# A change to a kernel

A Trainium2 kernel in Tile. Each change is traced through the code before it is run; then its result is given, and at the end why.

## The inputs

From the reference program:

~~~python
D_MODEL = 2048
BATCH = 1
SEQ = 512
DEPTH = 1
HEAD_DIM = 64
RWKV_WIDTH = 3 * D_MODEL // 8
POOL_WIDTH = D_MODEL // 4
SB_WIDTH = D_MODEL - RWKV_WIDTH - POOL_WIDTH
D_MIX = RWKV_WIDTH + POOL_WIDTH + SB_WIDTH
RWKV_HEADS = RWKV_WIDTH // HEAD_DIM
SB_HEADS = SB_WIDTH // HEAD_DIM
DECAY_RANK = 64
ICLR_RANK = 64
POOL_WINDOWS = (2, 4, 8, 16)
POOL_GROUPS = len(POOL_WINDOWS)
POOL_GROUP_WIDTH = POOL_WIDTH // POOL_GROUPS
SB_BLOCK = 128
RMS_EPS = 1e-6
GN_EPS = 64e-5
A_COLS = 4 * RWKV_WIDTH + DECAY_RANK + ICLR_RANK
B_COLS = 2 * POOL_WIDTH
C_COLS = 4 * SB_WIDTH
IN_COLS = A_COLS + B_COLS + C_COLS
kernel_name = "hymba_rwkv7_pool_stickbreak"
_first_inputs = setup_inputs
_narrow_inputs = setup_inputs
~~~

The reference program's inputs, by name, type and shape:

~~~text
x: float32 [1, 512, 2048]
norm_g: float32 [1, 2048]
w_in: float32 [1, 2048, 7296]
mu_a: float32 [1, 3200]
w_up: float32 [1, 64, 768]
w0: float32 [1, 768]
a_up: float32 [1, 64, 768]
a0: float32 [1, 768]
k_k: float32 [1, 768]
k_a: float32 [1, 768]
r_k: float32 [1, 12, 64]
gn_g: float32 [1, 768]
gn_b: float32 [1, 768]
pool_w: float32 [1, 4, 128, 128]
pool_scale: float32 [1, 512]
qn_g: float32 [1, 64]
kn_g: float32 [1, 64]
w_out: float32 [1, 2048, 2048]
~~~

## The kernel

This version passes the check below. Lines that stand in the diff are not repeated here, as marked.

~~~python
import math
from contextlib import ExitStack
import concourse.bass as bass
import concourse.tile as tile
from concourse import mybir
from concourse._compat import with_exitstack
F32 = mybir.dt.float32
F32R = mybir.dt.float32r
AF = mybir.ActivationFunctionType
ALU = mybir.AluOpType
P = 128
D = 2048
T = 512
HD = 64
C = 64
NC_ = T // C
KT = D // P
NPAIR = 6
NPOOL = 4
WINDOWS = (2, 4, 8, 16)
RMS_EPS = 1e-6
GN_EPS = 64e-5
V_G = 0
V_MU = 16
V_W0 = 41
V_A0 = 47
V_KK = 53
V_KA = 59
V_RK = 65
V_GNG = 71
V_GNB = 77
V_PS = 83
V_QN = 87
V_KN = 88
NV = 89
K_ID = 0
K_ONE = 128
K_STRICT = 256
K_INCL = 320
# ... lines 40 to 46 stand in the diff
        tiles += [("k", p), ("r", p), ("v", p), ("ga", p)]
        tiles += [("cq", p), ("ck", p), ("cv", p), ("cg", p)]
    for g in range(NPOOL):
        tiles += [("pu", g), ("pg", g)]
    return tiles
def tile_column(kind, i):
    rw, dec, pool = 768, 64, 512
    a_cols = 4 * rw + 2 * dec
    base = {
        "r": 0, "k": rw, "v": 2 * rw, "ga": 3 * rw, "wdad": 4 * rw,
        "pu": a_cols, "pg": a_cols + pool,
        "cq": a_cols + 2 * pool, "ck": a_cols + 2 * pool + rw,
        "cv": a_cols + 2 * pool + 2 * rw, "cg": a_cols + 2 * pool + 3 * rw,
    }[kind]
    return base + i * P
TILES = tile_order()
TILE_INDEX = {t: n for n, t in enumerate(TILES)}
MU_TILES = [t for t in TILES if t[0] in ("wdad", "k", "r", "v", "ga")]
MU_INDEX = {t: n for n, t in enumerate(MU_TILES)}
Y_TILE = {("a", i): i for i in range(6)} | {("b", i): 6 + i for i in range(4)} | {("c", i): 10 + i for i in range(6)}
@with_exitstack
def hybrid_trunk_kernel(ctx: ExitStack, tc: tile.TileContext, x, xT, w_in, w_out, vecs, consts, up_w, pool_w, out, tap=None):
    nc = tc.nc
    pe, dve, act, pool = nc.tensor, nc.vector, nc.scalar, nc.gpsimd
    cp = ctx.enter_context(tc.tile_pool(name="cp", bufs=1))
    hp = ctx.enter_context(tc.tile_pool(name="hp", bufs=1))
    wp = ctx.enter_context(tc.tile_pool(name="wp", bufs=2))
# ... lines 74 to 80 stand in the diff
    def name(s):
        uid[0] += 1
        return f"{s}_{uid[0]}"
    TW = T + 16
    def tmp(s="t", cols=T):
        return tp.tile([P, TW], F32, tag="t", name=name(s))[:, 0:cols]
# ... lines 87 to 93 stand in the diff
        return bank("c", 3, s)
    vec = cp.tile([P, NV], F32, name="vec")
    nc.sync.dma_start(out=vec, in_=vecs)
    kon = cp.tile([P, NK], F32, name="kon")
    ident = kon[:, K_ID:K_ID + P]
    bone = kon[:, K_ONE:K_ONE + P]
    strict = kon[:, K_STRICT:K_STRICT + C]
    incl = kon[:, K_INCL:K_INCL + C]
    unit = kon[:, K_UNIT:K_UNIT + 1]
    upw = cp.tile([P, 768], F32, name="upw")
    ones_c = cp.tile([P, P], F32, name="ones_c")
    dve.memset(ones_c, 1.0 / D)
    bmean = cp.tile([P, P], F32, name="bmean")
    biases = cp.tile([P, 4], F32, name="biases")
    for i, b in enumerate((RMS_EPS, GN_EPS, -0.5, 0.0)):
        dve.memset(biases[:, i:i + 1], b)
    eps_rms, eps_gn, neg_half = biases[:, 0:1], biases[:, 1:2], biases[:, 2:3]
    nvec = cp.tile([P, 14], F32, name="nvec")
    def load_constants():
        nc.sync.dma_start(out=kon, in_=consts)
        nc.sync.dma_start(out=upw, in_=up_w)
        dve.tensor_scalar(bmean, bone, 1.0 / HD, None, ALU.mult)
        dve.tensor_scalar(nvec[:, 0:12], vec[:, V_W0:V_W0 + 12], -1.0, None, ALU.mult)
        dve.tensor_scalar(nvec[:, 12:13], vec[:, V_QN:V_QN + 1], HD ** -0.5, None, ALU.mult)
    hh = [hp.tile([P, T], F32R, tag=f"hh{k}", name=f"hh{k}") for k in range(KT)]
    hl = [hp.tile([P, T], F32R, tag=f"hl{k}", name=f"hl{k}") for k in range(KT)]
    rstd = cp.tile([P, T], F32, name="rstd")
    ssum = [None]
    def load_h(k):
        xk = tmp("xk")
        nc.sync.dma_start(out=xk, in_=xT[k])
        g = vec[:, V_G + k:V_G + k + 1]
        act.activation(hh[k], xk, AF.Copy, scale=g)
        dve.scalar_tensor_tensor(hl[k], xk, g, hh[k].bitcast(F32), ALU.mult, ALU.subtract)
        if ssum[0] is None:
            ssum[0] = tmp("ssum")
            act.activation(ssum[0], xk, AF.Square)
        else:
# ... lines 132 to 142 stand in the diff
        return y0, t
    def emit_rstd():
        ms = gb("ms")
# ... lines 146 to 154 stand in the diff
        act.copy(out=wh, in_=raw)
# ... lines 156 to 168 stand in the diff
    fetched = {}
    def fetch(i):
        if i < len(stream) and i not in fetched:
            with tc.high_priority():
                fetched[i] = split_weights(stream[i])
    def weights(i):
        fetch(i)
        fetch(i + 1)
        return fetched.pop(i)
# ... lines 178 to 189 stand in the diff
        pool.memset(u[:, 0:1], 0.0)
# ... lines 191 to 197 stand in the diff
        e = tmp("e")
        if bias is None:
            act.activation(e, src, AF.Exp, scale=-1.0)
        else:
            act.activation(e, src, AF.Exp, scale=-1.0, bias=bias)
        pool.tensor_scalar(e, e, 1e18, None, ALU.min)
        act.activation(e, e, AF.Ln, bias=1.0)
        if post is None:
            act.activation(e, e, AF.Exp, scale=-1.0)
        else:
            act.activation(e, e, AF.Exp, scale=-1.0, bias=post)
        return e
    yt = {}
    def ytile(branch, i):
        n = Y_TILE[(branch, i)]
        yt[n] = yp.tile([P, T], F32, tag=f"y{n}", name=f"y{n}")
        return yt[n]
    def scratch(slot, s):
        return yp.tile([P, T], F32, tag=f"y{6 + slot}", name=name(s))
    def silu_into(dst, src):
# ... lines 218 to 232 stand in the diff
            dve.tensor_tensor_scan(c[:, cj], unit.to_broadcast([P, C]), lam[:, cj], 0.0, ALU.mult, ALU.add)
        e = tmp("E", NC_ * (C + 1)).rearrange("p (c t) -> p c t", c=NC_)
        pool.memset(e[:, :, 0:1], 1.0)
        c3 = c.rearrange("p (c t) -> p c t", t=C)
        act.activation(e[:, :, 1:], c3, AF.Exp, scale=-1.0)
        ei = lam
        act.activation(ei, c, AF.Exp)
# ... lines 240 to 300 stand in the diff
        s2v = s2.rearrange("(c h b) s t -> s c h b t", h=2, b=2)
        for h in range(2):
# ... lines 303 to 310 stand in the diff
            prv = pr[0:32, :j * m].rearrange("p (s t) -> p s t", t=m)
# ... lines 312 to 438 stand in the diff
                act.activation(n, zz, AF.Abs)
                act.activation(n, n, AF.Exp, scale=-1.0)
                act.activation(n, n, AF.Ln, bias=1.0)
                dve.scalar_tensor_tensor(n, zz, 0.0, n, ALU.max, ALU.add)
                d0 = segs[0][0] * P
                nd = len(segs)
                pat = [[0, nd], [-1, P]] if nd > 1 else [[-1, P]]
                diag = lambda t: t[:, d0:d0 + nd * P].rearrange("p (a t) -> p a t", a=nd) if nd > 1 else t[:, d0:d0 + P]
                pool.affine_select(out=diag(n), in_=diag(n), pattern=pat, compare_op=ALU.is_gt, fill=0.0, base=0, channel_multiplier=1)
                w = ap.tile([P, 512], F32, tag="w", bufs=4, name=name("w"))
                w = w[:, 0:width]
                for i, off in segs:
                    sg = slice(off, off + (i + 1) * P)
                    dve.tensor_tensor_scan(w[:, sg][:, ::-1], unit.to_broadcast([P, (i + 1) * P]), n[:, sg][:, ::-1], 0.0, ALU.mult, ALU.add)
                dve.tensor_tensor(w, zz, w, ALU.subtract)
                pool.affine_select(out=diag(w), in_=diag(w), pattern=pat, compare_op=ALU.is_gt, fill=-1e5, base=0, channel_multiplier=1)
                act.activation(w, w, AF.Exp)
# ... lines 456 to 461 stand in the diff
            for js, width in (((0,), 512), ((1, 3), 512), ((2,), 256)):
                tps = cb("wT")
                o2 = 0
# ... lines 465 to 490 stand in the diff
            nxt = tmp("psum", 16 + T)
            pool.memset(nxt[:, 0:16], 0.0)
            dve.tensor_tensor(nxt[:, 16:], cur[:, 16:], cur[:, 16 - span:16 + T - span], ALU.add)
            cur = nxt
            span *= 2
        d = tmp("pd")
        dve.scalar_tensor_tensor(d, cur[:, 16:], 1.0 / win, u[:, 16:], ALU.mult, ALU.subtract)
# ... lines 498 to 544 stand in the diff
        for tb in range(4):
            tag, bufs = tags[used % 8]
# ... lines 547 to 564 stand in the diff
    x = np.ascontiguousarray(f["x"][0])
    xT = np.ascontiguousarray(x.T).reshape(KT, P, T)
    w = f["w_in"][0]
    w_in = np.empty((len(TILES), P, KT, P), w.dtype)
    for n, (kind, i) in enumerate(TILES):
        c0 = tile_column(kind, i)
        w_in[n] = w[:, c0:c0 + P].reshape(KT, P, P).transpose(1, 0, 2)
    w_in = w_in.reshape(len(TILES), P, KT * P)
    order = list(range(6)) + list(range(10, 16)) + list(range(6, 10))
    wo = f["w_out"][0].reshape(KT, P, 4, 512)[order]
    w_out = np.ascontiguousarray(wo.reshape(KT // 2, 2, P, 4, 512).transpose(3, 0, 2, 1, 4)).reshape(4, KT // 2, P, 1024)
    vecs = np.zeros((P, NV), x.dtype)
    def put(at, v):
        v = np.asarray(v).reshape(-1, P)
        vecs[:, at:at + v.shape[0]] = v.T
    put(V_G, f["norm_g"][0])
    for n, (kind, i) in enumerate(MU_TILES):
        c0 = tile_column(kind, i)
        put(V_MU + n, f["mu_a"][0][c0:c0 + P])
    put(V_W0, f["w0"][0])
    put(V_A0, f["a0"][0])
    put(V_KK, f["k_k"][0])
    put(V_KA, f["k_a"][0])
    put(V_RK, f["r_k"][0])
    put(V_GNG, f["gn_g"][0])
    put(V_GNB, f["gn_b"][0])
    put(V_PS, f["pool_scale"][0])
    put(V_QN, np.tile(f["qn_g"][0], 2))
    put(V_KN, np.tile(f["kn_g"][0], 2))
    consts = np.zeros((P, NK), np.float32)
    i = np.arange(P)
    consts[:, K_ID:K_ID + P] = np.eye(P)
    consts[:, K_ONE:K_ONE + P] = (i[:, None] // HD) == (i[None, :] // HD)
    t = np.arange(C)
    consts[:, K_STRICT:K_STRICT + C] = (i[:, None] % C) < t[None, :]
    consts[:, K_INCL:K_INCL + C] = (i[:, None] % C) <= t[None, :]
    for g, win in enumerate(WINDOWS):
        consts[:, K_ICNT + 16 * g:K_ICNT + 16 * g + 16] = 1.0 / np.minimum(np.arange(1, 17), win)
    consts[:, K_UNIT] = 1.0
    up_w = np.concatenate([f["w_up"][0], f["a_up"][0]], axis=0)
    return {
        "x": x, "xT": xT, "w_in": w_in, "w_out": w_out, "vecs": vecs, "consts": consts,
        "up_w": np.ascontiguousarray(up_w), "pool_w": np.ascontiguousarray(f["pool_w"][0]),
    }
def kernel(**inputs):
    import numpy as np
    import concourse.bacc as bacc
    from concourse.bass_utils import run_bass_kernel_spmd
    arrays = _pack(inputs)
    nc = bacc.Bacc("TRN2", target_bir_lowering=False, num_devices=1)
    args = {}
    for n, a in arrays.items():
        args[n] = nc.dram_tensor(f"in_{n}", a.shape, mybir.dt.from_np(a.dtype), kind="ExternalInput").ap()
    out = nc.dram_tensor("out_0", (T, D), F32, kind="ExternalOutput").ap()
    with tile.TileContext(nc) as tc:
        hybrid_trunk_kernel(tc, *args.values(), out)
    r = run_bass_kernel_spmd(nc, [{f"in_{n}": a for n, a in arrays.items()}], core_ids=[0])
    return np.asarray(r.results[0]["out_0"]).reshape(1, T, D)
~~~

## The check

Each version is built for the chip and then run in the instruction-level simulator with its race detector on. The run must end, and the outputs must be finite and agree with the reference within bounds. A version can fail by a data race, a semaphore race, a deadlock, NaN or inf, wrong values, a read of memory that it has not written, or a refusal by the build. The simulator fills memory that was never written with NaN and refuses most reads of bytes that still belong to an earlier tile. Tile gives a tile its slot at its first write; tiles of one tag take their slots in the order in which the code first writes them, while other ready work may be reordered; a deadlock over slots is found when the kernel is built. The race detector takes semaphore waits and drains, with what follows from them, as order. Queue order serves between TensorE's matmuls and transposes, except in the row-tile case below; on another engine it does not order a compute instruction's write after an earlier compute instruction's read, whatever the distance. It also counts as data races, when nothing orders them, two engines on one PSUM bank and 32-partition quadrant, reads included; two matmuls from different row tiles of one tiling mode into one bank and quadrant; and two Pool instructions in which different Q7 cores both read or both write the same 16 partitions, the cores being counted from each operand's start partition. A wait on an engine's compute instruction covers its earlier compute instructions. Most reads of SBUF or PSUM bytes last written under another tensor's name are refused, padding included.

## Change 1, to the kernel above

~~~diff
--- before.py
+++ after.py
@@ -40,7 +40,8 @@
 K_ICNT = 384
 K_UNIT = 448
 NK = 449
-TILE_WDAD = 0
+NFIRST = 3
+HOP = 0.7
 def tile_order():
     tiles = [("wdad", 0)]
     for p in range(NPAIR):
@@ -74,7 +75,7 @@
     yp = ctx.enter_context(tc.tile_pool(name="yp", bufs=1))
     rp = ctx.enter_context(tc.tile_pool(name="rp", bufs=1))
     ap = ctx.enter_context(tc.tile_pool(name="ap", bufs=1))
-    tp = ctx.enter_context(tc.tile_pool(name="tp", bufs=13))
+    tp = ctx.enter_context(tc.tile_pool(name="tp", bufs=15))
     dr = ctx.enter_context(tc.tile_pool(name="dr", bufs=2, space=bass.MemoryType.DRAM))
     ps = ctx.enter_context(tc.tile_pool(name="ps", bufs=1, space=bass.MemoryType.PSUM))
     uid = [0]
@@ -87,7 +88,7 @@
     def bank(tag, bufs, s):
         return ps.tile([P, 512], F32, tag=tag, bufs=bufs, name=name(s))
     def pj():
-        return bank("pj", 3, "pj")
+        return bank("pj", 2, "pj")
     def gb(s="g"):
         return bank("g", 2, s)
     def cb(s="c"):
@@ -132,11 +133,11 @@
             sq = tmp("sq")
             act.activation(sq, xk, AF.Square)
             pool.tensor_tensor(ssum[0], ssum[0], sq, ALU.add)
-    def newton_rsqrt(ms, eps, bias):
+    def newton_rsqrt(ms, eps, bias, t=None):
         y0 = tmp("y0")
         act.activation(y0, ms, AF.Ln, bias=bias)
         act.activation(y0, y0, AF.Exp, scale=-0.5)
-        t = tmp("nt")
+        t = tmp("nt") if t is None else t
         dve.tensor_tensor(t, y0, y0, ALU.mult)
         dve.scalar_tensor_tensor(t, ms, eps, t, ALU.add, ALU.mult)
         dve.tensor_scalar(t, t, -0.5, 1.5, ALU.mult, ALU.add)
@@ -146,9 +147,40 @@
         pe.matmul(ms, ones_c, ssum[0], start=True, stop=True)
         y0, t = newton_rsqrt(ms, RMS_EPS, eps_rms)
         dve.tensor_tensor(rstd, y0, t, ALU.mult)
+    now = [0.0]
+    tasks = []
+    def mm(o, lhsT, rhs, start=True, stop=True):
+        pe.matmul(o, lhsT, rhs, start=start, stop=stop)
+        n = 1
+        for e in rhs.shape[1:]:
+            n *= e
+        now[0] += max(64, n) * (1 if rhs.dtype == F32R else 4) / 2400.0
+    def transpose(o, src):
+        pe.transpose(o, src, ident)
+        now[0] += 0.06
+    def spawn(gen):
+        tasks.append([gen, 0.0, False])
+    def pump(force=False):
+        again = True
+        while again:
+            again = False
+            for t in list(tasks):
+                if t[1] <= now[0] or force:
+                    try:
+                        d = next(t[0])
+                    except StopIteration:
+                        tasks.remove(t)
+                        continue
+                    if d is None:
+                        t[1] = now[0] + 0.01
+                        blocked = True
+                    else:
+                        t[1] = now[0] + d
+                        again = again or force
+    got = {}
     HK = KT // 2
     def split_weights(src):
-        raw = wp.tile([P, HK * P], F32, tag="raw", bufs=3, name=name("raw"))
+        raw = wp.tile([P, HK * P], F32, tag="raw", bufs=2, name=name("raw"))
         nc.sync.dma_start(out=raw, in_=src)
         wh = wp.tile([P, HK * P], F32R, tag="wh", name=name("wh"))
         wl = wp.tile([P, HK * P], F32R, tag="wl", name=name("wl"))
@@ -156,13 +188,14 @@
         dve.tensor_tensor(wl, raw, wh.bitcast(F32), ALU.subtract)
         return wh, wl
     def three(out_ps, ah, al, bh, bl, first, last):
-        pe.matmul(out_ps, ah, bh, start=first, stop=False)
-        pe.matmul(out_ps, ah, bl, start=False, stop=False)
-        pe.matmul(out_ps, al, bh, start=False, stop=last)
+        mm(out_ps, ah, bh, first, False)
+        mm(out_ps, ah, bl, False, False)
+        mm(out_ps, al, bh, False, last)
     stream = []
-    for n in range(len(TILES)):
+    for n in range(NFIRST, len(TILES)):
         for half in range(2):
             stream.append(w_in[n, :, half * HK * P:(half + 1) * HK * P])
+    first_out = len(stream)
     for n in range(4):
         for kk in range(KT // 2):
             stream.append(w_out[n, kk])
@@ -178,12 +211,17 @@
     def project(n):
         o = pj()
         for half in range(2):
-            wh, wl = weights(2 * n + half)
+            wh, wl = weights(2 * (n - NFIRST) + half)
             for j in range(HK):
                 k = half * HK + j
                 sl = slice(j * P, (j + 1) * P)
                 three(o, wh[:, sl], wl[:, sl], hh[k], hl[k], k == 0, k == KT - 1)
+                pump()
         return o
+    def scaled(o):
+        u = tmp("u")
+        dve.tensor_tensor(u, o, rstd, ALU.mult)
+        return u
     def shifted(o, n, dst=None):
         mu = vec[:, V_MU + MU_INDEX[TILES[n]]:V_MU + MU_INDEX[TILES[n]] + 1]
         u = tmp("u", T + 1)
@@ -191,7 +229,7 @@
         dve.tensor_tensor(u[:, 1:], o, rstd, ALU.mult)
         d = tmp("d")
         pool.tensor_tensor(d, u[:, :T], u[:, 1:], ALU.subtract)
-        s = dst if dst is not None else tmp("s")
+        s = dst if dst is not None else d
         dve.scalar_tensor_tensor(s, d, mu, u[:, 1:], ALU.mult, ALU.add)
         return s
     def sigmoid(src, bias=None, post=None):
@@ -218,15 +256,30 @@
         s = sigmoid(src)
         pool.tensor_tensor(dst, src, s, ALU.mult)
     wa = cp.tile([P, T], F32, name="wa")
-    def rwkv_prepare(p, n0):
+    lo, hi = slice(0, HD), slice(HD, P)
+    quad = ((0, lo, hi), (1, hi, lo))
+    B = 32
+    def rwkv(p):
         col = lambda v: vec[:, v + p:v + p + 1]
-        ks = shifted(project(n0), n0)
+        while ("k", p) not in got:
+            yield None
+        ks = got.pop(("k", p))
         dec = gb("dec")
-        pe.matmul(dec, upw[0:HD, p * P:(p + 1) * P], wa[0:HD, :], start=True, stop=True)
+        mm(dec, upw[0:HD, p * P:(p + 1) * P], wa[0:HD, :])
         lam = sigmoid(dec, bias=nvec[:, p:p + 1], post=neg_half)
+        yield 0.5
         av = gb("av")
-        pe.matmul(av, upw[HD:P, p * P:(p + 1) * P], wa[HD:P, :], start=True, stop=True)
+        mm(av, upw[HD:P, p * P:(p + 1) * P], wa[HD:P, :])
         a = sigmoid(av, bias=nvec[:, 6 + p:7 + p])
+        sq = tmp("sq")
+        act.activation(sq, ks, AF.Square, scale=col(V_KK))
+        yield 3.0
+        ss = gb("ss")
+        mm(ss, bone, sq)
+        rn = sq
+        dve.tensor_scalar(rn, ss, 1e-24, None, ALU.max)
+        act.activation(rn, rn, AF.Ln)
+        act.activation(rn, rn, AF.Exp, scale=-0.5)
         c = tmp("c")
         for j in range(NC_):
             cj = slice(j * C, (j + 1) * C)
@@ -240,61 +293,53 @@
         ei3 = ei.rearrange("p (c t) -> p c t", t=C)
         ec = rp.tile([P, NC_], F32, tag="ec", name=name("ec"))
         pool.tensor_copy(out=ec, in_=e[:, :, C])
-        sq = c
-        act.activation(sq, ks, AF.Square, scale=col(V_KK))
-        ss = gb("ss")
-        pe.matmul(ss, bone, sq, start=True, stop=True)
-        rn = tmp("rn")
-        dve.tensor_scalar(rn, ss, 1e-24, None, ALU.max)
-        act.activation(rn, rn, AF.Ln)
-        act.activation(rn, rn, AF.Exp, scale=-0.5)
+        yield 1.5
         kkn = rn
         dve.scalar_tensor_tensor(kkn, ks, col(V_KK), rn, ALU.mult, ALU.mult)
         kk3 = kkn.rearrange("p (c t) -> p c t", t=C)
-        ba = tmp("ba")
+        ba = c
         dve.tensor_tensor(ba, kkn, a, ALU.mult)
         ba3 = ba.rearrange("p (c t) -> p c t", t=C)
         kp = a
         dve.tensor_scalar(a, a, 1.0, col(V_KA), ALU.subtract, ALU.mult)
         dve.scalar_tensor_tensor(kp, a, 1.0, ks, ALU.add, ALU.mult)
         kp3 = kp.rearrange("p (c t) -> p c t", t=C)
+        while p > 0 and not done.get(("rwkv", p - 1)):
+            yield None
+        yield 0.5
         bk = rp.tile([P, NC_, 2, C], F32, tag="bk", name=name("bk"))
         amr = rp.tile([P, NC_, 3, C], F32, tag="amr", name=name("amr"))
-        lo, hi = slice(0, HD), slice(HD, P)
         for h, s in ((0, lo), (1, hi)):
             dve.scalar_tensor_tensor(bk[s, :, h, :], ba3[s], -1.0, ei3[s], ALU.mult, ALU.mult)
             dve.tensor_tensor(bk[s, :, 1 - h, :], kp3[s], ei3[s], ALU.mult)
             dve.tensor_tensor(amr[s, :, h, :], kk3[s], e[s, :, 0:C], ALU.mult)
-        rs = shifted(project(n0 + 1), n0 + 1)
+            yield 1.0
+        while ("r", p) not in got:
+            yield None
+        rs = got.pop(("r", p))
         r3 = rs.rearrange("p (c t) -> p c t", t=C)
         dve.tensor_tensor(amr[:, :, 2, :], r3, e[:, :, 1:], ALU.mult)
         m1 = tmp("m1")
         dve.scalar_tensor_tensor(m1, rs, col(V_RK), kp, ALU.mult, ALU.mult)
-        bn = gb("bn")
-        pe.matmul(bn, bone, m1, start=True, stop=True)
+        yield 3.0
         bkt = rp.tile([P, NC_, P], F32, tag="bkt", name=name("bkt"))
         rx = rp.tile([P, NC_, 2, C], F32, tag="rx", name=name("rx"))
         lt = rp.tile([P, NC_, C], F32, tag="lt", name=name("lt"))
+        ms = strict.rearrange("p (o t) -> p o t", o=1)
+        mi = incl.rearrange("p (o t) -> p o t", o=1)
         for half in range(2):
             cs = slice(4 * half, 4 * half + 4)
-            for h, s in ((0, lo), (1, hi)):
+            for h, s, other in quad:
                 g = gb("gm")
                 for j in range(4):
                     cc = 4 * half + j
                     rhs = amr[s, cc, 0:3:2, :] if h == 0 else amr[s, cc, 1:3, :]
-                    pe.matmul(g[:, j * P:(j + 1) * P], bk[s, cc, :, :], rhs, start=True, stop=True)
+                    mm(g[:, j * P:(j + 1) * P], bk[s, cc, :, :], rhs)
                 g4 = g.rearrange("p (c a t) -> p c a t", c=4, a=2)
-                other = hi if h == 0 else lo
-                ms = strict.rearrange("p (o t) -> p o t", o=1)
-                mi = incl.rearrange("p (o t) -> p o t", o=1)
                 dve.tensor_tensor(lt[s, cs, :], g4[s, :, 0, :], ms[s].to_broadcast([HD, 4, C]), ALU.mult)
                 dve.tensor_tensor(amr[other, cs, h, :], g4[other, :, 0, :], ms[other].to_broadcast([HD, 4, C]), ALU.mult)
                 dve.tensor_tensor(rx[:, cs, h, :], g4[:, :, 1, :], mi.to_broadcast([P, 4, C]), ALU.mult)
-            tr = gb("tr")
-            for j in range(4):
-                pe.transpose(tr[:, j * P:(j + 1) * P], bk[:, 4 * half + j, :, :], ident)
-            act.copy(out=bkt[:, cs, :], in_=tr.rearrange("p (c t) -> p c t", c=4))
-        B = 32
+                yield 1.0
         s1 = dr.tile([32, B, B], F32, tag="s1", name=name("s1"))
         s2 = dr.tile([32, B, B], F32, tag="s2", name=name("s2"))
         s1v = s1.rearrange("(c h b) s t -> s c h b t", h=2, b=2)
@@ -303,8 +348,15 @@
             for b in range(2):
                 r0 = h * HD + b * B
                 nc.sync.dma_start(out=s1v[:, :, h, b, :], in_=lt[r0:r0 + B, :, b * B:(b + 1) * B])
+        for half in range(2):
+            tr = gb("tr")
+            for j in range(4):
+                transpose(tr[:, j * P:(j + 1) * P], bk[:, 4 * half + j, :, :])
+            act.copy(out=bkt[:, 4 * half:4 * half + 4, :], in_=tr.rearrange("p (c t) -> p c t", c=4))
+            yield 1.5
         blk = rp.tile([32, B, B], F32, tag="bk", name=name("blk"))
         nc.sync.dma_start(out=blk, in_=s1)
+        yield 5.0
         for j in range(1, B - 1):
             m = B - 1 - j
             pr = tmp("pr")
@@ -312,127 +364,134 @@
             dve.tensor_tensor(prv, blk[:, 0:j, j:j + 1].to_broadcast([32, j, m]),
                               blk[:, j:j + 1, j + 1:B].to_broadcast([32, j, m]), ALU.mult)
             dve.tensor_tensor(blk[:, 0:j, j + 1:B], blk[:, 0:j, j + 1:B], prv, ALU.add)
+            if j % 2 == 0:
+                yield 1.3
         pool.memset(blk.rearrange("p s t -> p (s t)")[:, 0:B * B:B + 1], 1.0)
         nc.sync.dma_start(out=s2, in_=blk)
         for h in range(2):
             for b in range(2):
                 r0 = h * HD + b * B
                 nc.sync.dma_start(out=lt[r0:r0 + B, :, b * B:(b + 1) * B], in_=s2v[:, :, h, b, :])
+        bn = gb("bn")
+        mm(bn, bone, m1)
+        while ("v", p) not in got:
+            yield None
+        vs = got.pop(("v", p))
+        bv = scratch(0, "bv")
+        dve.tensor_tensor(bv, bn, vs, ALU.mult)
+        uv = rp.tile([P, NC_, 2, C], F32, tag="uv", name=name("uv"))
+        vt = gb("vt")
+        for j in range(4):
+            transpose(vt[:, j * P:(j + 1) * P], vs[:, j * P:(j + 1) * P])
+        vt4 = vt.rearrange("p (c h v) -> p c h v", c=4, h=2)
+        for h, dst in ((0, hi), (1, lo)):
+            for par, src in ((0, lo), (1, hi)):
+                dve.tensor_copy(out=uv[dst, par::2, h, :], in_=vt4[src, :, h, :])
+        yield 8.0
         xt = tmp("xt")
         dve.transpose(xt, lt.rearrange("p c t -> p (c t)"))
         xt3 = xt.rearrange("p (c t) -> p c t", t=C)
+        yield 2.0
         q1 = gb("q1")
         w1 = tmp("w1", NC_ * B)
         for cc in range(NC_):
             for h in range(2):
                 r0 = h * HD
-                pe.matmul(q1[r0 + B:r0 + 2 * B, cc * B:(cc + 1) * B], lt[r0:r0 + B, cc, B:C], xt3[r0:r0 + B, cc, 0:B], start=True, stop=True)
+                mm(q1[r0 + B:r0 + 2 * B, cc * B:(cc + 1) * B], lt[r0:r0 + B, cc, B:C], xt3[r0:r0 + B, cc, 0:B])
         for h in range(2):
             r0 = h * HD + B
             dve.tensor_copy(out=w1[r0:r0 + B, :], in_=q1[r0:r0 + B, :NC_ * B])
+        yield 2.0
         q2 = gb("q2")
         for cc in range(NC_):
             for h in range(2):
                 r0 = h * HD
-                pe.matmul(q2[r0:r0 + B, cc * B:(cc + 1) * B], w1[r0 + B:r0 + C, cc * B:(cc + 1) * B], lt[r0 + B:r0 + C, cc, B:C], start=True, stop=True)
+                mm(q2[r0:r0 + B, cc * B:(cc + 1) * B], w1[r0 + B:r0 + C, cc * B:(cc + 1) * B], lt[r0 + B:r0 + C, cc, B:C])
         for h in range(2):
             r0 = h * HD
             dve.tensor_copy(out=lt[r0:r0 + B, :, B:C], in_=q2[r0:r0 + B, :NC_ * B].rearrange("p (c t) -> p c t", t=B))
-        vs = shifted(project(n0 + 2), n0 + 2)
-        bv = scratch(0, "bv")
-        dve.tensor_tensor(bv, bn, vs, ALU.mult)
-        uv = rp.tile([P, NC_, 2, C], F32, tag="uv", name=name("uv"))
-        vt = gb("vt")
-        for j in range(4):
-            pe.transpose(vt[:, j * P:(j + 1) * P], vs[:, j * P:(j + 1) * P], ident)
-        vt4 = vt.rearrange("p (c h v) -> p c h v", c=4, h=2)
-        for h, dst in ((0, hi), (1, lo)):
-            for par, src in ((0, lo), (1, hi)):
-                dve.tensor_copy(out=uv[dst, par::2, h, :], in_=vt4[src, :, h, :])
-        gs = shifted(project(n0 + 3), n0 + 3)
-        gate = ytile("a", p)
-        silu_into(gate, gs)
-        return dict(amr=amr, bkt=bkt, rx=rx, lt=lt, uv=uv, ec=ec, bv=bv, gate=gate)
-    def rwkv_chain(p, z):
-        col = lambda v: vec[:, v + p:v + p + 1]
-        amr, bkt, rx, lt, uv, ec = (z[n] for n in ("amr", "bkt", "rx", "lt", "uv", "ec"))
-        quad = ((0, slice(0, HD), slice(HD, P)), (1, slice(HD, P), slice(0, HD)))
         y = scratch(1, "yc")
         sv = rp.tile([P, 2, C], F32, tag="sv", bufs=3, name=name("sv"))
         for h, s, o in quad:
             pool.memset(sv[s, h, :], 0.0)
             pool.tensor_copy(out=sv[o, h, :], in_=uv[o, 0, h, :])
+        yield 2.0
         for cc in range(NC_):
             wps = cb("w")
             for h, s, o in quad:
-                pe.matmul(wps[s, 0:C], amr[:, cc, h, :], sv[:, h, :], start=True, stop=True)
+                mm(wps[s, 0:C], amr[:, cc, h, :], sv[:, h, :])
             wsb = rp.tile([P, C], F32, tag="wsb", bufs=2, name=name("wsb"))
             dve.tensor_copy(out=wsb, in_=wps[:, 0:C])
-            ups = cb("u")
-            for h, s, o in quad:
-                pe.matmul(ups[s, 0:C], lt[s, cc, :], wsb[s, :], start=True, stop=True)
-            dve.tensor_copy(out=uv[0:HD, cc, 0, :], in_=ups[0:HD, 0:C])
-            act.copy(out=uv[HD:P, cc, 1, :], in_=ups[HD:P, 0:C])
             if cc + 1 < NC_:
-                sps = cb("s")
-                for h, s, o in quad:
-                    pe.matmul(sps[s, 0:C], bkt[:, cc, h * HD:(h + 1) * HD], uv[:, cc, h, :], start=True, stop=True)
                 svn = rp.tile([P, 2, C], F32, tag="sv", bufs=3, name=name("sv"))
                 se = rp.tile([P, C], F32, tag="se", bufs=2, name=name("se"))
                 for h, s, o in quad:
                     pool.tensor_scalar(se[s, :], sv[s, h, :], ec[s, cc:cc + 1], None, ALU.mult)
                     pool.tensor_copy(out=svn[o, h, :], in_=uv[o, cc + 1, h, :])
+            yield HOP
+            ups = cb("u")
+            for h, s, o in quad:
+                mm(ups[s, 0:C], lt[s, cc, :], wsb[s, :])
+            dve.tensor_copy(out=uv[0:HD, cc, 0, :], in_=ups[0:HD, 0:C])
+            act.copy(out=uv[HD:P, cc, 1, :], in_=ups[HD:P, 0:C])
+            yield HOP
+            if cc + 1 < NC_:
+                sps = cb("s")
+                for h, s, o in quad:
+                    mm(sps[s, 0:C], bkt[:, cc, h * HD:(h + 1) * HD], uv[:, cc, h, :])
+                for h, s, o in quad:
                     dve.scalar_tensor_tensor(svn[s, h, :], sps[s, 0:C], ec[s, cc:cc + 1], se[s, :], ALU.mult, ALU.add)
             yps = cb("y")
             for h, s, o in quad:
-                pe.matmul(yps[s, 0:C], sv[s, h, :], amr[s, cc, 2, :], start=True, stop=False)
+                mm(yps[s, 0:C], sv[s, h, :], amr[s, cc, 2, :], True, False)
             for h, s, o in quad:
-                pe.matmul(yps[s, 0:C], uv[:, cc, h, :], rx[:, cc, h, :], start=False, stop=True)
+                mm(yps[s, 0:C], uv[:, cc, h, :], rx[:, cc, h, :], False, True)
             act.copy(out=y[:, cc * C:(cc + 1) * C], in_=yps[:, 0:C])
             if cc + 1 < NC_:
                 sv = svn
+                yield HOP
+        done[("rwkv", p)] = True
+        yield 1.5
         mu = gb("mu")
-        pe.matmul(mu, bmean, y, start=True, stop=True)
+        mm(mu, bmean, y)
         dve.tensor_tensor(y, y, mu, ALU.subtract)
         sq = tmp("sq")
         act.activation(sq, y, AF.Square)
+        yield 3.5
         var = gb("var")
-        pe.matmul(var, bmean, sq, start=True, stop=True)
+        mm(var, bmean, sq)
         act.activation(sq, var, AF.Ln, bias=eps_gn)
         act.activation(sq, sq, AF.Exp, scale=-0.5)
         dve.scalar_tensor_tensor(y, y, col(V_GNG), sq, ALU.mult, ALU.mult)
-        dve.scalar_tensor_tensor(y, y, col(V_GNB), z["bv"], ALU.add, ALU.add)
-        dve.tensor_tensor(z["gate"], y, z["gate"], ALU.mult)
-    def qk_norm(o, gain, dst):
-        raw = tmp("qr")
-        dve.tensor_tensor(raw, o, rstd, ALU.mult)
-        sq = tmp("qs")
-        act.activation(sq, raw, AF.Square)
-        ms = gb("qm")
-        pe.matmul(ms, bmean, sq, start=True, stop=True)
-        y0, t = newton_rsqrt(ms, RMS_EPS, eps_rms)
-        dve.scalar_tensor_tensor(raw, raw, gain, y0, ALU.mult, ALU.mult)
-        dve.tensor_tensor(dst, raw, t, ALU.mult)
-    def attention(p, n0):
-        q = scratch(2, "q")
-        k = scratch(3, "k")
-        qk_norm(project(n0), nvec[:, 12:13], q)
-        qk_norm(project(n0 + 1), vec[:, V_KN:V_KN + 1], k)
-        vs = tmp("av")
-        dve.tensor_tensor(vs, project(n0 + 2), rstd, ALU.mult)
-        vt = ap.tile([P, 4, P], F32, tag="vt", name=name("vt"))
-        vps = gb("vps")
-        for j in range(4):
-            pe.transpose(vps[:, j * P:(j + 1) * P], vs[:, j * P:(j + 1) * P], ident)
-        act.copy(out=vt, in_=vps.rearrange("p (j c) -> p j c", j=4))
-        wts = []
+        dve.scalar_tensor_tensor(y, y, col(V_GNB), bv, ALU.add, ALU.add)
+        gate = yt[Y_TILE[("a", p)]]
+        dve.tensor_tensor(gate, y, gate, ALU.mult)
+    def attention(p):
+        qk = []
+        for kind, gain, slot in (("cq", nvec[:, 12:13], 2), ("ck", vec[:, V_KN:V_KN + 1], 3)):
+            while (kind, p) not in got:
+                yield None
+            raw = got.pop((kind, p))
+            dst = scratch(slot, kind)
+            sq = tmp("qs")
+            act.activation(sq, raw, AF.Square)
+            yield 2.0
+            ms = gb("qm")
+            mm(ms, bmean, sq)
+            y0, t = newton_rsqrt(ms, RMS_EPS, eps_rms, sq)
+            dve.scalar_tensor_tensor(raw, raw, gain, y0, ALU.mult, ALU.mult)
+            dve.tensor_tensor(dst, raw, t, ALU.mult)
+            qk.append(dst)
+        q, k = qk
+        yield 8.0
+        head = []
         for h in range(2):
             s = slice(h * HD, (h + 1) * HD)
             blocks = {}
             for segs, width in ((((3, 0),), 512), (((2, 0), (0, 384)), 512), (((1, 0),), 256)):
                 z = gb("z")
                 for i, off in segs:
-                    pe.matmul(z[:, off:off + (i + 1) * P], q[s, i * P:(i + 1) * P], k[s, 0:(i + 1) * P], start=True, stop=True)
+                    mm(z[:, off:off + (i + 1) * P], q[s, i * P:(i + 1) * P], k[s, 0:(i + 1) * P])
                 zz = z[:, 0:width]
                 n = ap.tile([P, 512], F32, tag="n", bufs=2, name=name("n"))
                 n = n[:, 0:width]
@@ -456,6 +515,18 @@
                 for i, off in segs:
                     for j in range(i + 1):
                         blocks[(i, j)] = w[:, off + j * P:off + (j + 1) * P]
+                yield 3.0
+            head.append(blocks)
+            if h == 0:
+                while ("cv", p) not in got:
+                    yield None
+                vs = got.pop(("cv", p))
+                vt = ap.tile([P, 4, P], F32, tag="vt", name=name("vt"))
+                vps = gb("vps")
+                for j in range(4):
+                    transpose(vps[:, j * P:(j + 1) * P], vs[:, j * P:(j + 1) * P])
+                act.copy(out=vt, in_=vps.rearrange("p (j c) -> p j c", j=4))
+            yield 4.0
             wt = ap.tile([P, 1280], F32, tag="wt", name=name("wt"))
             pos = {}
             off = 0
@@ -465,26 +536,29 @@
                 for j in js:
                     pos[j] = off + o2
                     for i in range(j, 4):
-                        pe.transpose(tps[:, o2:o2 + P], blocks[(i, j)], ident)
+                        transpose(tps[:, o2:o2 + P], blocks[(i, j)])
                         o2 += P
                 dst = wt[:, off:off + width]
                 (dve.tensor_copy if js[0] != 1 else act.copy)(out=dst, in_=tps[:, 0:width])
                 off += width
-            wts.append((wt, pos))
+                yield 1.0
+            yield 1.5
             if h == 0:
-                o = cb("o")
+                o = ps.tile([P, 512], F32, tag="o", name=name("o"))
             for j in range(4):
-                pe.matmul(o[s, j * P:T], vt[:, j, s], wt[:, pos[j]:pos[j] + T - j * P], start=(j == 0), stop=(j == 3))
-        gr = tmp("gr")
-        dve.tensor_tensor(gr, project(n0 + 3), rstd, ALU.mult)
-        y = ytile("c", p)
-        silu_into(y, gr)
+                mm(o[s, j * P:T], vt[:, j, s], wt[:, pos[j]:pos[j] + T - j * P], j == 0, j == 3)
+        while ("cg", p) not in got:
+            yield None
+        y = yt[Y_TILE[("c", p)]]
         dve.tensor_tensor(y, o, y, ALU.mult)
-    def pooling(g, n0):
+        done[("att", p)] = True
+    def pooling(g):
+        while ("pu", g) not in got:
+            yield None
+        u = got.pop(("pu", g))
         win = WINDOWS[g]
-        u = tmp("pu", 16 + T)
-        pool.memset(u[:, 0:16], 0.0)
-        dve.tensor_tensor(u[:, 16:], project(n0), rstd, ALU.mult)
+        pw = tmp("pw", P)
+        nc.sync.dma_start(out=pw, in_=pool_w[g])
         cur = u
         span = 1
         while span < win:
@@ -498,47 +572,84 @@
         edge = tp.tile([P, 16], F32, tag="edge", bufs=1, name=name("edge"))
         dve.tensor_tensor(edge[:, 0:win], cur[:, 16:16 + win], kon[:, K_ICNT + g * 16:K_ICNT + g * 16 + win], ALU.mult)
         dve.tensor_tensor(d[:, 0:win], edge[:, 0:win], u[:, 16:16 + win], ALU.subtract)
-        pw = tmp("pw", P)
-        nc.sync.dma_start(out=pw, in_=pool_w[g])
+        yield 4.0
         o = gb("po")
-        pe.matmul(o, pw, d, start=True, stop=True)
-        gr = tmp("pg")
-        dve.tensor_tensor(gr, project(n0 + 1), rstd, ALU.mult)
-        y = ytile("b", g)
-        silu_into(y, gr)
+        mm(o, pw, d)
+        while ("pg", g) not in got:
+            yield None
+        y = yt[Y_TILE[("b", g)]]
         dve.scalar_tensor_tensor(y, o, vec[:, V_PS + g:V_PS + g + 1], y, ALU.mult, ALU.mult)
+        done[("pool", g)] = True
+    done = {}
     act.preload_act_table_set("natural_log_exp_and_others")
-    for k in range(KT):
-        load_h(k)
-        if k == 1:
-            fetch(0)
+    def finish(n, o):
+        kind, i = TILES[n]
+        if kind == "wdad":
+            shifted(o, n, wa)
+            th = act.activation(wa[0:HD, :], wa[0:HD, :], AF.Tanh)
+            with tc.issue_after(th.ins):
+                act.preload_act_table_set("natural_log_exp_and_others")
+        elif kind in ("k", "r", "v"):
+            got[(kind, i)] = shifted(o, n)
+        elif kind == "ga":
+            silu_into(ytile("a", i), shifted(o, n))
+        elif kind in ("cq", "ck", "cv"):
+            got[(kind, i)] = scaled(o)
+        elif kind == "cg":
+            silu_into(ytile("c", i), scaled(o))
+            got[(kind, i)] = True
+        elif kind == "pu":
+            u = tmp("pu", 16 + T)
+            pool.memset(u[:, 0:16], 0.0)
+            dve.tensor_tensor(u[:, 16:], o, rstd, ALU.mult)
+            got[(kind, i)] = u
+        else:
+            silu_into(ytile("b", i), scaled(o))
+            got[(kind, i)] = True
+    first = [pj(), pj(), cb("first")][:NFIRST]
+    KQ = 4
+    for kq in range(KT // KQ):
+        parts = []
+        for k in range(kq * KQ, (kq + 1) * KQ):
+            load_h(k)
+        for n in range(NFIRST):
+            raw = tmp("fr")
+            nc.sync.dma_start(out=raw, in_=w_in[n, :, kq * KQ * P:(kq + 1) * KQ * P])
+            fh = tp.tile([P, TW], F32R, tag="t", name=name("fh"))[:, 0:T]
+            fl = tp.tile([P, TW], F32R, tag="t", name=name("fl"))[:, 0:T]
+            act.copy(out=fh, in_=raw)
+            dve.tensor_tensor(fl, raw, fh.bitcast(F32), ALU.subtract)
+            parts.append((fh, fl))
+        for j in range(KQ):
+            k = kq * KQ + j
+            for n in range(NFIRST):
+                sl = slice(j * P, (j + 1) * P)
+                three(first[n], parts[n][0][:, sl], parts[n][1][:, sl], hh[k], hl[k], k == 0, k == KT - 1)
     load_constants()
+    fetch(0)
     emit_rstd()
-    o0 = project(0)
-    shifted(o0, 0, wa)
-    th = act.activation(wa[0:HD, :], wa[0:HD, :], AF.Tanh)
-    with tc.issue_after(th.ins):
-        act.preload_act_table_set("natural_log_exp_and_others")
-    n = 1
+    for n in range(NFIRST):
+        finish(n, first[n])
     for p in range(NPAIR):
-        z = rwkv_prepare(p, n)
-        rwkv_chain(p, z)
-        attention(p, n + 4)
-        n += 8
+        spawn(rwkv(p))
+        spawn(attention(p))
     for g in range(NPOOL):
-        pooling(g, n)
-        n += 2
-    if tap is not None:
-        for i in range(KT):
-            nc.sync.dma_start(out=tap[i], in_=yt[i])
+        spawn(pooling(g))
+    for n in range(NFIRST, len(TILES)):
+        finish(n, project(n))
     order = list(range(6)) + list(range(10, 16)) + list(range(6, 10))
+    while len(tasks) > 1:
+        pump(True)
     yh, yl = {}, {}
-    for i, k in enumerate(order):
+    def split_y(i):
+        k = order[i]
+        while 6 <= k < 10 and tasks:
+            pump(True)
         yh[k] = hp.tile([P, T], F32R, tag=f"hh{i}", name=f"yh{k}")
         yl[k] = hp.tile([P, T], F32R, tag=f"hl{i}", name=f"yl{k}")
         act.copy(out=yh[k], in_=yt[k])
         dve.tensor_tensor(yl[k], yt[k], yh[k].bitcast(F32), ALU.subtract)
-    tags = (("pj", 3), ("pj", 3), ("pj", 3), ("g", 2), ("g", 2), ("c", 3), ("c", 3), ("c", 3))
+    tags = (("c", 3), ("c", 3), ("c", 3), ("pj", 2), ("pj", 2), ("g", 2), ("g", 2), ("o", 1))
     used = 0
     for nb in range(4):
         accs = []
@@ -547,18 +658,24 @@
             used += 1
             accs.append(bank(tag, bufs, "oacc"))
         for i in range(KT):
+            if nb == 0:
+                split_y(i)
             if i % 2 == 0:
-                wh, wl = weights(2 * len(TILES) + nb * (KT // 2) + i // 2)
+                wh, wl = weights(first_out + nb * (KT // 2) + i // 2)
             k = order[i]
             sl = slice((i % 2) * 512, (i % 2) * 512 + 512)
             for tb in range(4):
                 ts_ = slice(tb * P, (tb + 1) * P)
                 three(accs[tb], yh[k][:, ts_], yl[k][:, ts_], wh[:, sl], wl[:, sl], i == 0, i == KT - 1)
+            pump()
         for tb in range(4):
             xr = tmp("xr")
             nc.sync.dma_start(out=xr, in_=x[tb * P:(tb + 1) * P, nb * 512:(nb + 1) * 512])
             dve.tensor_tensor(xr, accs[tb], xr, ALU.add)
             nc.sync.dma_start(out=out[tb * P:(tb + 1) * P, nb * 512:(nb + 1) * 512], in_=xr)
+    if tap is not None:
+        for i in range(KT):
+            nc.sync.dma_start(out=tap[i], in_=yt[i])
 def _pack(inputs):
     import numpy as np
     f = {n: np.asarray(a) for n, a in inputs.items()}
~~~

### Trace

1. Hunks in order.
- Constants: `NFIRST = 3`, `HOP = 0.7`.
- Pools: `tp` 13 to 15 buffers, `raw` 3 to 2, `pj` 3 to 2 banks, and a new one-bank tag `"o"`.
- `newton_rsqrt` takes an optional `t`; `mm`, `transpose`, `spawn`, `pump`, `got` are new.
- `stream` starts at tile 3; `project` calls `pump()` 16 times; `scaled` is new; `shifted` writes into `d`.
- `rwkv`, `attention` and `pooling` become generators sharing tags t, g, c, y6 to y9 and the `rp`/`ap` tags.
- `finish`, a first phase by quarters, `split_y`, and new output bank tags.

2. PSUM: pj 2 + g 2 + c 3 + o 1 = 8 banks, exactly the bank count the Trainium skill's PSUM page gives.

3. SBUF bytes per partition.
- cp: 384+1824+3072+512+512+32+64+2048+2048 = 10496. hp: 32 x 2048 = 65536. wp: 6 x 4096 = 24576. yp: 16 x 2048 = 32768.
- rp: 32+4096+6144+4096+4096+2048+4096+1536+512+512 = 27168.
- ap: 2048+4096+8192+5120 = 19456. tp: 15 x 2112 + 64 = 31744.
- Sum 211744 against about 212,800. It fits by about 1,100 bytes; the change adds 4224 and frees 4096.

4. Indices. `len(TILES)` = 1+48+8 = 57. `stream` has 2 x 54 = 108 entries before `w_out`, which is `first_out`. `weights(2 * (n - NFIRST) + half)` runs 0 to 107. The first phase reads columns kq*512 to kq*512+512 for kq = 0..3, and k = 4kq+j covers 0..15 with start at k = 0 and stop at 15. Correct. `fetch(0)` and the later `fetch(i + 1)` keep two wh/wl pairs alive, which is the buffer count; pair i is fully read before i+2 is traced.

5. First-phase t slots: `ssum`, the xk/sq temporaries, three raws and six of fh/fl. Beyond the tile being read, only `ssum` and up to six fh/fl are held for later-traced readers, so 15 slots suffice. `first[2]` sits in a c bank until `finish(2)`, before any task runs.

6. In-place changes. `s = ... else d` makes the last operation of `shifted` read and write `d` elementwise, with u a separate tile. `newton_rsqrt(..., sq)` overwrites `sq` after the matmul that read it, an order Tile tracks. `ba = c` overwrites c after both exponentials have read it. All value-preserving.

7. Do the values reach their readers? `gate = yt[...("a", p)]` needs `ga`, one project (16 pumps) after v. After v the generator still yields 8, 2, 2, 2 and 23 HOPs, so ga is traced earlier. Attention and pooling wait explicitly on cg and pg. `while len(tasks) > 1`: after the last project `pooling(3)` has not yet seen `pg`, so a lone remaining task is that one, and `split_y` forces it before k = 6..9. If rwkv 5 also remained, the count is two and all are forced.

8. PSUM banks held across a yield. dec, av, ss, gm, tr, q1, q2, z, w, u, s, y and tps are read out before the yield that follows. Held: `bn` until v, `o` on its own bank, and `po` until pg. v precedes bn comfortably. Row tiles: gm for h = 0 and h = 1 use separate g banks, and reuse passes through a release after the reader. Yps halves land in different quadrants. The head halves of `o` use full-K stationaries in different quadrants, each started at its own j = 0.

9. `ec` has one buffer and rwkv(p) writes it before its gate, while rwkv(p-1) reads its own until the chain ends. Can that cycle? The copy waits; the older chain needs nothing from the new ec, and other ready Pool work may pass. The new bk and amr come after `done[("rwkv", p-1)]`, so they meet released slots.

10. The t count when rwkv(p) is gated: lam, kp, kkn, c, e (5), r(p), perhaps v(p), two or three temporaries of `finish`, and the older task's sq. About 11, under 15. Attention adds raw, sq, y0 around qm and the cv tile until its transposes, at a later offset.

11. ap tags: a head has three w tiles out of four, all transposed before the next head writes; wt of head 0 is read by `o` matmuls first. Attention p lasts roughly 80 to 95 pumps from cq, below the 128-pump period, so two do not overlap.

12. The y6 to y9 tags: scratch bv is y6, the tag of `ytile("b", 0)`; yc is y7, that of b1. Here a cycle is conceivable. po0 holds a g bank until b0 is written; b0 waits for rwkv 5's last read of bv. If po1 takes the other g bank before rwkv 5's `var` in code order, var waits on po0 or po1, po0 waits on bv, and bv waits on var. So the order must be estimated.

13. One pump is 3 x 512/2400 = 0.64. From the gate to done, undisturbed: 1+2+2+5, gm 8, tr 6, 8, loop 15 x 3 = 45, then 13+4+4+4, then 23 x 2 = 46, totalling 148. Other tasks' matmuls advance `now`: a z event (0.853) in the 1.3 loop saves two pumps, a transpose group in the chain saves one. Rwkv 0: gate at pump 10, loop ending near 81, chain from about 103, done about 139, which is 27 past k1 (pump 112). Rwkv 1 from offset 27: chain from about 116, done about 151, offset 23 past k2. The lag settles near 25 rather than growing.

14. Rwkv 5, counted from k5: gate near 25, done about 151 to 155, mu three pumps later, var six more: about 160 to 164. pu0 arrives at 128, po0 near 136, pg0 at 144, pu1 at 160, and po1 after `yield 4.0`, near 167. So var is traced before po1 by a few pumps; mu and var pass through the free bank, bv is read, b0 is written and po0 is released. bv itself is allocated near 95 to 105, before b0 at 144. The cycle stays open, with a thin margin.

15. Output tags: nb 0 takes c, c, c, pj; nb 1 pj, g, g, o; then the same again. po3 is released during nb 0, before g is asked for. `yh` reuses the hh slots after all projections.

16. Weighing: no certain fault was found. The riskiest new access is the write of b0 into y6 while bv lives, closed by the estimated order of `var = gb("var")` ahead of pooling 1's `o = gb("po")`. The forecast is a pass, with a slot deadlock as the main alternative.

Verdict before the run: it passes the check (chance of passing: 69 in 100).

### Result

The version deadlocked.

~~~text
DeadlockException: Deadlock detected!
Tile yh10_8200 (needed by I-8202, InstTensorCopy from kernel.py::650) is waiting for a slot of tag 'hh6' of pool 'hp' (bufs=1); all of that tag's slots are held by hh6_100.
Tile yh0_8085 (needed by I-8087, InstTensorCopy from kernel.py::650) is waiting for a slot of tag 'hh0' of pool 'hp' (bufs=1); all of that tag's slots are held by hh0_94.
Tile yh11_8222 (needed by I-8224, InstTensorCopy from kernel.py::650) is waiting for a slot of tag 'hh7' of pool 'hp' (bufs=1); all of that tag's slots are held by hh7_101.
Tile yh1_8108 (needed by I-8110, InstTensorCopy from kernel.py::650) is waiting for a slot of tag 'hh1' of pool 'hp' (bufs=1); all of that tag's slots are held by hh1_95.
Tile yh12_8238 (needed by I-8240, InstTensorCopy from kernel.py::650) is waiting for a slot of tag 'hh8' of pool 'hp' (bufs=1); all of that tag's slots are held by hh8_102.
Tile yh2_8124 (needed by I-8126, InstTensorCopy from kernel.py::650) is waiting for a slot of tag 'hh2' of pool 'hp' (bufs=1); all of that tag's slots are held by hh2_96.
Tile yh13_8260 (needed by I-8262, InstTensorCopy from kernel.py::650) is waiting for a slot of tag 'hh9' of pool 'hp' (bufs=1); all of that tag's slots are held by hh9_103.
Tile yh3_8146 (needed by I-8148, InstTensorCopy from kernel.py::650) is waiting for a slot of tag 'hh3' of pool 'hp' (bufs=1); all of that tag's slots are held by hh3_97.
Tile y6_7471 (needed by I-7479, InstTensorTensor from kernel.py::257) is waiting for a slot of tag 'y6' (without tag= or offset=, a tile's tag is its name) of pool 'yp' (bufs=1); all of that tag's slots are held by bv_1338_7063.
Tile mu_1468_7733 (needed by I-7734, InstMatmult from kernel.py::153) is waiting for a slot of tag 'g' of pool 'ps' (bufs=2); all of that tag's slots are held by po_1393_7361, po_1463_7707.
Tile pj_1481_7837 (needed by I-7844, InstM
  line 736, in kernel: with tile.TileContext(nc) as tc:
~~~

## Trying a fix

Step 12 names this cycle: y6_7471 is b0, waiting for bv_1338_7063; po_1393_7361 and po_1463_7707 hold both g banks, so mu_1468_7733, even before var, gets none. Pooling must trace its g banks after the last rwkv and attention. The message is cut at pj_1481_7837.

~~~diff
--- before.py
+++ after.py
@@ -467,4 +467,5 @@
         gate = yt[Y_TILE[("a", p)]]
         dve.tensor_tensor(gate, y, gate, ALU.mult)
+        done[("rwkv_out", p)] = True
     def attention(p):
         qk = []
@@ -557,4 +558,6 @@
             yield None
         u = got.pop(("pu", g))
+        while not (done.get(("rwkv_out", NPAIR - 1)) and done.get(("att", NPAIR - 1))):
+            yield None
         win = WINDOWS[g]
         pw = tmp("pw", P)
~~~

Every `po` is now traced after rwkv 5 has read bv and y and after attention 5 has read q and k, so b0 to b3 wait only for earlier g work. While gated, a group keeps one t tile for `pu` and up to two for its unwritten b tile, about six to eight of 15. Forced pumping still ends, since neither awaited task needs pooling. PSUM and SBUF totals stay. The cut message may hide another slot cycle or a race. Chance of passing: 77 in 100.

The patched version passed the check.

The run confirms that no slot cycle is left at build and that the values hold; it was not run on a chip. The patch cures the fault by coded order. The statement before the run that pooling must also follow the last attention asks for more than the printed messages show, since no printed line names a tile of attention. That wait was not tested alone, and b2 and b3 need only the `z` matmuls of attention 5, the last readers of q and k in y8 and y9. The wait also stands before the window sums, which need no bank; the cycle calls for it only before `o = gb("po")`. Among the orders still left to delays are `bv` before `ytile("b", 0)`, `yc` before `ytile("b", 1)`, and `ga` before `gate = yt[...]`.

## Why change 1 failed

The rule comes from the stated slot behaviour and the message: a slot or bank stays held until its last reader has run, so the work that leads to that reader must not need a bank when every bank of the tag is held by a tile whose own reader waits, directly or through other work, for that slot. In the earlier kernel `rwkv_chain` was traced whole before any `pooling`, so the last read of `bv` stood in the code before any request for a pooling bank.

On a chip. The build stops while the instructions are being ordered, so no program exists and nothing reaches a chip.

The trace in hindsight. Step 12 found the cycle, with `var` where the message has `mu`; steps 13 and 14 closed it with an unsupported estimate. Step 13 sums 148 pumps undisturbed, then puts rwkv 0 from "gate at pump 10" to "done about 139": 129 pumps, 19 fewer, with no list of the matmuls that saved them. Step 14 applies a similar discount to pair 5. Without it, gate 25 plus 148 plus 3 puts mu near 176, after po1 near 167. Step 14's statements that var is traced before po1 and that mu and var pass through the free bank are false: `name` counts upwards, and the message has `po_1463` before `mu_1468`, so both po tiles were asked for before mu.

The printed code showed that no condition tied `o = gb("po")` to the end of `rwkv(5)`, only `yield` delays. A margin of a few pumps could not close the question. The patched version puts a condition there.

Step 8 was also incomplete: po0 is held not merely "until pg" but until b0 can be written into `y6`, which needs bv released; po1 likewise needs b1 in `y7`, which needs yc released. Step 16 named the right place but called an estimate a closing line.

To carry over. When generators interleaved by estimated delays share a tag and a bank pool, look for a task that holds a bank which it frees only once the tag's new tile is written. If such holders can take every bank that the work up to the old tile's last reader needs, trace that reader first by a coded wait, keep a bank that they can never take, or give the new tile a slot of its own. An estimated order with a few steps of margin does not close a cycle.
